# A change to a kernel

A Trainium2 kernel in raw Bass. Each change is traced through the code before it is run; then its result is given, and at the end why.

## The inputs

From the reference program:

~~~python
D_MODEL = 1024
BATCH = 1
SEQ = 1024
DEPTH = 2
DEC_BATCH = 8
DEC_SEQ = 1
PAST_LEN = 1024
PAGE_SIZE = 128
N_A = DEPTH // 2
N_B = DEPTH - N_A
M_HEADS = 4
M_DK = 128
M_DV = 256
M_CHUNK = 64
M_IN = 2 * M_HEADS * M_DK + 2 * M_HEADS * M_DV + 2 * M_HEADS
D_FF = 2816
CONV_W = 3
MLA_HEADS = 16
Q_LORA = 384
KV_LORA = 256
QK_NOPE = 64
QK_ROPE = 32
V_HEAD = 64
ROPE_THETA = 10000.0
Q_BLOCK = 128
ATT_SCALE = (QK_NOPE + QK_ROPE) ** -0.5
EPS = 1e-6
kernel_name = 'yoco_mlstm_mla_convffn_adaln_step'
~~~

The reference program's inputs, by name, type and shape:

~~~text
x_prompt: float32 [1, 1024, 1024]
x_sample: float32 [8, 1, 1024]
state_mlstm_C: float32 [1, 8, 4, 128, 256]
state_mlstm_n: float32 [1, 8, 4, 128]
state_mlstm_m: float32 [1, 8, 4]
state_conv: float32 [2, 8, 2, 2816]
cache_ckv: float32 [80, 128, 256]
cache_kpe: float32 [80, 128, 32]
page_table: int32 [8, 8]
c_prompt: float32 [1, 1024]
c_sample: float32 [8, 1024]
g_norm1: float32 [2, 1024]
g_norm2: float32 [2, 1024]
w_ada: float32 [2, 1024, 6144]
b_ada: float32 [2, 6144]
w_up: float32 [2, 1024, 5632]
w_conv: float32 [2, 3, 2816]
b_conv: float32 [2, 2816]
w_down: float32 [2, 2816, 1024]
w_m_in: float32 [1, 1024, 3080]
b_m_gates: float32 [1, 8]
g_m_head: float32 [1, 4, 256]
w_m_out: float32 [1, 1024, 1024]
g_kv_in: float32 [1024]
w_ada_kv: float32 [1024, 2048]
b_ada_kv: float32 [2048]
w_dkv: float32 [1024, 288]
g_kv: float32 [256]
w_uk: float32 [256, 16, 64]
w_uv: float32 [256, 16, 64]
w_dq: float32 [1, 1024, 384]
g_q: float32 [1, 384]
w_uq: float32 [1, 384, 1536]
w_o: float32 [1, 1024, 1024]
g_final: float32 [1024]
~~~

## The kernel

This version passes the check below. Parts that the changes do not touch are left out, as marked.

~~~python
from contextlib import ExitStack, contextmanager
import concourse.bass as bass
from concourse import mybir
F32 = mybir.dt.float32
F32R = mybir.dt.float32r
I32 = mybir.dt.int32
ALU = mybir.AluOpType
ACT = mybir.ActivationFunctionType
AX = mybir.AxisListType
P = 128
D = 1024
KT = D // P
SEQ = 1024
NS = 8
NT = SEQ + NS
CH = NT // 3
NC9 = NS + 1
HEADS = 4
DV = 256
NCK = SEQ // P
# ... lines 21 to 42 left out
T_HEAD, TPH = 3, 22
T_COLS = T_HEAD + 2
T_N1 = T_HEAD + HEADS * TPH
# ... lines 46 to 129 left out
def program(nc, t, ctx):
# ... lines 131 to 134 left out
    def slot(T):
        s = 3 * (T % 2)
        return ps[:, s:s + 3, 0:CH]
    def flat(T, n, off=0):
        o = 1536 * (T % 2) + off
        return psf[:, o:o + n]
# ... lines 141 to 166 left out
    ident = R("ident", [P, P])
    ones = R("ones", [P, P])
# ... lines 169 to 183 left out
    hs = R("h_tokens", [P, NCK, DV + 1])
# ... lines 185 to 197 left out
    sd, sh, sq2 = R("s_den", [P, 2, NS]), R("s_h", [P, 2, NS]), R("s_sq", [P, 2, NS])
# ... lines 199 to 214 left out
    M = dict(hnh=hnh_m, hnl=hnl_m, qT=nbuf_m[:, 0:NT], kT=nbuf_m[:, NT:2 * NT],
             vT=nbuf_m[:, 2 * NT:4 * NT].rearrange("p (j n) -> p j n", j=2),
             of=nbuf_m[:, 0:2 * NT].rearrange("p (j n) -> p j n", j=2),
             so=nbuf_m[:, 2 * NT:4 * NT].rearrange("p (j n) -> p j n", j=2),
             dm=dm, p=p_, wk=wk, qw=qw, oh=oh, ol=ol, hs=hs, va=va, bc=bc, cs=cs, caug=caug, ns=ns_,
             bs=bs, cols=cols, colh=colh, cmask=cmask, kiw=kiw, prod=prod, vs=vs, sd=sd, sh=sh,
             sq2=sq2, sv=sv, hv=hv, hd=hd, gh=gh, ghl=ghl, bg=bg, m0=m0, mp=mp, g=g_, li=li, lf=lf,
# ... lines 222 to 357 left out
    w_head = sem("w_head")
# ... lines 359 to 364 left out
    full = sem("full")
# ... lines 366 to 383 left out
    samp_dve = sem("samp_dve")
# ... lines 385 to 442 left out
    free = [sem("free0"), sem("free1")]
    kv_loaded = [[sem(f"kv_loaded{b}{s}") for s in range(GS)] for b in range(2)]
    A = Steps(nc.scalar, act_step)
    def fl(eng, T, i=0, tper=0):
        eng.wait_ge(full, T + 1 + i * tper)
    def ev(eng, T, i=0, tper=0):
        eng.wait_ge(free[T % 2], T // 2 + 1 + i * (tper // 2))
    def take(T, i=0, tper=0):
        if not (isinstance(i, int) and T // 2 + i * (tper // 2) == 0):
            nc.tensor.wait_ge(free[T % 2], T // 2 + i * (tper // 2))
# ... lines 453 to 458 left out
    def split_unit(u, i, per, free_fill, tper, n=KT):
        pool, s = nc.gpsimd, ring(u + per)
        pool.wait_ge(w_loaded[u % 2], (u // 2 + 1) * 16 + i * (per // 2 * 16))
        if free_fill is not None:
            fl(pool, free_fill, i, tper)
        for k in range(0, n, 2):
            ins = pool.tensor_tensor(hi[s][:, k:k + 2, :], raw[u % 2][:, k:k + 2, :],
                                     ones[:, :].unsqueeze(1).to_broadcast([P, 2, P]), ALU.mult)
# ... lines 467 to 489 left out
    def pe_ada_unit(a, bank, w):
        for k in range(2):
            kt = 2 * a + k
            q = 32 * (kt % 4)
            mm = nc.tensor.matmul(ps[q:q + 32, bank, :], sc[:, kt * NC9:kt * NC9 + 32],
                                  w[:, 4 * k:4 * k + 4, :].rearrange("p q c -> p (q c)"),
                                  start=(kt < 4), stop=(kt >= 4))
# ... lines 497 to 529 left out
    def pe_up(u, i, per, T, tper, xh, xl, wait_k=None, part_used=None, between=None):
        pe, s = nc.tensor, ring(u + per)
        pe.wait_ge(w_split, u + 1 + i * per)
        take(T, i, tper)
        for kt in range(KT):
            if wait_k is not None:
                pe.wait_ge(hn_ready, wait_k + kt)
            mm = products(lambda c: slot(T)[:, c, :], hi[s][:, kt, :], lo[s][:, kt, :],
                          xh[:, kt, :], xl[:, kt, :], THIRDS, kt == 0, kt == KT - 1)
            if part_used is not None and kt < KT - 1:
                mm.then_inc(part_used, 1)
            if between is not None and kt < KT - 1:
                between(kt)
        mm.then_inc(full, 1)
    def pe_up_two(u, T, xh, xl, wait_k, samples=0):
        pe, s = nc.tensor, (ring(u), ring(u + 1))
        pe.wait_ge(w_split, u + 2)
        for g in range(2):
            take(T + g)
        for kt in range(KT):
            pe.wait_ge(hn_ready, wait_k + max(kt, samples))
            for g in range(2):
                mm = products(lambda c: slot(T + g)[:, c, :], hi[s[g]][:, kt, :], lo[s[g]][:, kt, :],
                              xh[:, kt, :], xl[:, kt, :], THIRDS, kt == 0, kt == KT - 1)
                if kt == KT - 1:
                    mm.then_inc(full, 1)
    def pe_down(us, i, per, T, tper, tiles, tile_ready=None):
        nc.tensor.wait_ge(w_split, us[-1] + 1 + i * per)
        for m in range(KT):
            take(T + m, i, tper)
            for j, (u, (xh, xl)) in enumerate(zip(us, tiles)):
                if m == 0 and tile_ready is not None:
                    tile_ready(j)
                mm = products(lambda c: slot(T + m)[:, c, :], hi[ring(u + per)][:, m, :],
                              lo[ring(u + per)][:, m, :], xh, xl, THIRDS, j == 0, j == len(us) - 1)
            mm.then_inc(full, 1)
    def dve_add_down(T, i, tper, gate, tmp):
        dve = nc.vector
        for m in range(KT):
            fl(dve, T + m, i, tper)
            g = mod[:, gate + m, 0:1]
            v = slot(T + m)
# ... lines 572 to 577 left out
            dve.tensor_tensor(tmp[:, m, :], v[:, 2, SEQ - 2 * CH:CH], mod[:, gate + m, 1:NC9],
                              ALU.mult).then_inc(free[(T + m) % 2], 1)
# ... lines 580 to 582 left out
    def act_squares(n, x_final, B):
        act = nc.scalar
        for k in range(KT):
            x_final(k)
            used = 6 * n + (0 if k < 2 else max(1, k - 2))
            if used:
                act.wait_ge(sq_used, used)
# ... lines 590 to 615 left out
    def pe_total_prompt(n, T, B):
        pe = nc.tensor
        pe.wait_ge(sq_used, 6 * n + 6)
        take(T)
        for a, b in SUMS[:2]:
            pe.matmul(flat(T, b - a, a), ones[:, :], B["acc"][:, a:b], start=True, stop=False)
        pe.wait_ge(sq_ready, 9 * n + 8)
        for a, b in SUMS[:2]:
            pe.matmul(flat(T, b - a, a), ones[:, :], B["sq"][1][:, a:b], start=False, stop=True)
    def pe_total_samples(r, T, B):
        pe = nc.tensor
        pe.wait_ge(ss_ready, r + 1)
        pe.matmul(flat(T, NS, SEQ), ones[:, :], B["acc"][:, SEQ:NT], start=True, stop=True)\
          .then_inc(full, 1)
    def act_rstd(T, width, dst):
        act = nc.scalar
        A.link(act.activation(ln_now[:, :], ones[:, 0:1], ACT.Ln))
        fl(act, T)
        A.link(act.activation(dst, flat(T, NT), ACT.Ln, scale=1.0 / width, bias=eps[:, 0:1]))
        act.activation(dst, dst, ACT.Exp, scale=-0.5).then_inc(free[T % 2], 1)
    def dve_norm_out(n, T, gain, scale_tile, shift_tile, B, S, used=None, keep=False, between=None):
# ... lines 637 to 643 left out
        for k in range(KT + 1):
# ... lines 645 to 649 left out
            if k == (1 if used is None else 4):
# ... lines 651 to 655 left out
                if used is not None:
                    fl(dve, used)
# ... lines 658 to 666 left out
    def act_norm_out(n, shift_tile, B, used=None):
        act = nc.scalar
        for k in range(KT):
            if used is not None and k < KT - 1:
                act.wait_ge(hn_used, k + 1)
            elif used is not None:
                fl(act, used)
            act.wait_ge(xr_ready, 8 * n + k + 1)
            if k >= 2:
                act.wait_ge(hn_ready, 9 * n + k - (used is not None and k <= 4))
# ... lines 677 to 684 left out
    def sp_ffn(U, ada, l, F):
# ... lines 686 to 693 left out
        fl(nc.sync, (T_N1, T_N3)[l])
# ... lines 695 to 717 left out
    def pe_ffn(n, U, T, F, ada):
# ... lines 719 to 733 left out
        def down(i, per, tper, U2, T2):
            pe.wait_ge(h_ready, base + 2 * i)
            pe_down([U2, U2 + 1], i, per, T2, tper, [(hh[:, f, :], hl[:, f, :]) for f in range(2)])
# ... lines 737 to 749 left out
    def conv_tile(S_dve, F, f, i, T, tper, hbase):
# ... lines 751 to 769 left out
        fl(dve, T + 1, i, tper)
        dve.wait_ge(sil_ready, hbase + 2 * i + f + 1)
        dve.tensor_tensor(ht[:, f, :].rearrange("p (c n) -> p c n", n=CH),
                          si[:, :].rearrange("p (c n) -> p c n", n=CH), slot(T + 1),
                          ALU.mult).then_inc(free[(T + 1) % 2], 1)
# ... lines 775 to 778 left out
    def dve_ffn(S, n, layer, T, F, gate, ada):
# ... lines 780 to 783 left out
        def round_(i, tper, T2, first):
            S.done(dve.tensor_copy(F["cwl"][:, :, :], F["cw"][:, bass.ds(2 * i, 2), :]))
            S.link(dve.tensor_copy(F["cbl"][:, :, :, :], F["cb"][:, bass.ds(2 * i, 2), :, :]))
            conv_tile(S, F, 0, i, T2, tper, hbase)
            if ada is not None and first:
                dve_ada_rows(ada, 6)
            if not first:
                dve_add_down(T2 + 2, i, tper, gate, F["tmp"])
# ... lines 792 to 794 left out
            conv_tile(S, F, 1, i, T2 + (2 if first else 10), tper, hbase)
# ... lines 796 to 799 left out
            elif ada is not None:
# ... lines 801 to 810 left out
    def act_ffn(n, layer, T, F):
        act = nc.scalar
        hbase = 22 * layer
        def tile(f, i, T2, tper, first):
            if not first:
                act.wait_ge(cv_ready, hbase + 2 * i + f - 1)
            elif layer:
# ... lines 818 to 820 left out
            fl(act, T2, i, tper)
            act.activation(F["aext"][:, f, 2:].rearrange("p (c n) -> p c n", n=CH), slot(T2), ACT.Copy)\
               .then_inc(free[T2 % 2], 1)
            act.wait_ge(cv_ready, hbase + 2 * i + f + 1)
            act.activation(F["sil"][:, :], F["cv"][:, :], ACT.Silu).then_inc(sil_ready, 1)
            ev(act, T2 + 1, i, tper)
            if not first:
                fl(act, T + 13 - 12, i, 12)
            act.activation(F["hh"][:, f, :], F["htmp"][:, f, :], ACT.Copy).then_inc(hh_ready, 1)
        for f in range(2):
            tile(f, 0, T + 2 * f, 0, True)
        with act.Fori(1, 11) as i:
            for f in range(2):
                tile(f, i, T + 4 + 10 * f - 12, 12, False)
    def head_fill(h):
        if isinstance(h, int) and h == 0:
            return lambda k: T_HEAD + k - (k < 3)
        return lambda k: T_HEAD + k
    def sp_mlstm(M):
        sp = nc.sync
        rows, bc, bs = M["rows"], M["bc"], M["bs"]
        for k in range(4):
            load_unit(U_HEAD + k)
            if k:
                for a in range(2):
                    load_ada(4 * G_HEAD + 2 * (k - 1) + a)
        sp.wait_ge(rows_ready, 1)
        sp.dma_start(t["row_scratch"], rows[:, :, :]).then_inc(scratch, 16)
        sp.dma_start(t["m_prompt"], M["m"][:, SEQ - 1:SEQ]).then_inc(out_done, 16)
        sp.dma_start(t["m_sample"], M["m"][:, SEQ:NT]).then_inc(out_done, 16)
        sp.wait_ge(scratch, 16)
        sp.wait_ge(out_done, 32)
        def head_loads(h):
            rs = t["row_scratch"][bass.ds(h, 1)]
            sp.dma_start(bc[:, :, :], rs[:, 0:2, :].to_broadcast([P, 2, NT])).then_inc(head_loaded, 16)
            sp.dma_start(bs[:, :], rs[:, 2, SEQ:NT].to_broadcast([P, NS])).then_inc(head_loaded, 16)
            sp.dma_start(M["cs"][:, :, :], t["state_C"][bass.ds(h, 1)].rearrange("h b d v -> d (h b) v"))\
              .then_inc(head_loaded, 16)
            sp.dma_start(M["ns"][:, :], t["state_n"][bass.ds(h, 1)].rearrange("h d b -> d (h b)"))\
              .then_inc(head_loaded, 16)
        def head_outs(h):
            sp.dma_start(t["C_prompt"][bass.ds(h, 1)].rearrange("h d v -> d (h v)"), M["caug"][:, 0:DV])\
              .then_inc(head_out, 16)
            sp.dma_start(t["n_prompt"][bass.ds(h, 1)].rearrange("h d v -> d (h v)"), M["caug"][:, DV:DV + 1])\
              .then_inc(head_out, 16)
            sp.dma_start(t["C_sample"][bass.ds(h, 1)].rearrange("h b d v -> d (h b) v"), M["cs"][:, :, :])\
              .then_inc(head_out, 16)
            sp.dma_start(t["n_sample"][bass.ds(h, 1)].rearrange("h d b -> d (h b)"), M["ns"][:, :])\
              .then_inc(head_out, 16)
        def units(h, ks):
            for k in ks:
                load_unit(U_HEAD + k, h, UPH)
        def ada(h, ks):
            for k in ks:
                load_ada(4 * G_HEAD + k, h, 4 * GPH)
        def rest_of_head(h, ks):
            for k in ks:
                units(h, [k])
                ada(h, range(2 * k - 2, 2 * k))
        head_loads(0)
        rest_of_head(0, range(4, 7))
        units(0, [7])
        with sp.Fori(1, HEADS) as h:
            units(h, range(2))
            ada(h, range(2))
            sp.wait_ge(head_free, h)
            head_outs(h - 1)
            sp.wait_ge(head_out, 64 * h)
            head_loads(h)
            rest_of_head(h, range(2, 7))
            units(h, [7])
        sp.wait_ge(head_free, HEADS)
# ... lines 893 to 899 stand in the diff
                at = used0 if isinstance(h, int) and h + shift == 0 else used
                split_unit(U_HEAD + shift * UPH + k, h, UPH, at[k] + shift * TPH, TPH)
        split_unit(0, 0, 0, None, 0)
        split_unit(U_HEAD, 0, 0, None, 0)
        split_unit(U_HEAD + 1, 0, 0, T_GATES, 0)
        units(0, range(2, UPH))
        units(0, range(2), 1)
        with nc.gpsimd.Fori(1, HEADS - 1) as h:
            units(h, range(2, UPH))
            units(h, range(2), 1)
        units(HEADS - 1, range(2, UPH))
    def gate_rows(S, M):
        dve = nc.vector
        g, li, lf, m, b, rows, t3 = M["g"], M["li"], M["lf"], M["m"], M["b"], M["rows"], M["t3"]
        S.done(dve.memset(t3[:, :], 0.0))
        fl(dve, T_GATES)
        v = slot(T_GATES)
        c3 = lambda a: a.rearrange("p (c n) -> p c n", n=CH)
        S.done(dve.tensor_scalar(c3(li[:, :]), v[0:HEADS], M["bg"][:, 0:1], None, ALU.add))
        dve.tensor_copy(c3(g[:, :]), v[64:64 + HEADS]).then_inc(free[T_GATES % 2], 1)
        ev(dve, T_GATES)
        S.link(dve.tensor_scalar(g[:, :], g[:, :], M["bg"][:, 1:2], None, ALU.add))
        S.link(dve.tensor_scalar(lf[:, :], g[:, :], 0.0, None, ALU.min))
        S.done(dve.scalar_tensor_tensor(m[:, :], g[:, :], -1.0, g[:, :], ALU.mult, ALU.max))
        S.sync()
        dve.sem_inc(row_dve, 1)
        dve.wait_ge(row_act, 1)
        S.link(dve.tensor_tensor(lf[:, :], lf[:, :], g[:, :], ALU.subtract))
        S.done(dve.tensor_tensor_scan(m[:, 0:SEQ], lf[:, 0:SEQ], li[:, 0:SEQ], 0.0, ALU.add, ALU.max))
        S.done(dve.tensor_tensor_scan(b[:, 0:SEQ], M["reset"][:, :], lf[:, 0:SEQ], 0.0, ALU.mult, ALU.add))
        S.link(dve.tensor_tensor(b[:, SEQ:NT], lf[:, SEQ:NT], M["m0"][:, :], ALU.add))
        S.link(dve.tensor_tensor(m[:, SEQ:NT], b[:, SEQ:NT], li[:, SEQ:NT], ALU.max))
        S.link(dve.tensor_tensor(rows[:, 0, :], b[:, :], m[:, :], ALU.subtract))
        S.done(dve.tensor_tensor(t3[0:HEADS, :], li[:, 0:SEQ], b[:, 0:SEQ], ALU.subtract))
        S.done(dve.memset(M["mp"][:, 0:1], 0.0))
        ck = lambda a: a.rearrange("p (c n) -> p c n", n=P)
        S.done(dve.tensor_copy(M["mp"][:, 1:NCK], ck(m[:, 0:SEQ])[:, 0:NCK - 1, P - 1]))
        S.link(dve.tensor_copy(rows[:, 1, SEQ:NT], rows[:, 0, SEQ:NT]))
        S.done(dve.tensor_tensor(ck(rows[:, 1, 0:SEQ]), ck(rows[:, 0, 0:SEQ]),
                                 M["mp"][:, :].unsqueeze(2).to_broadcast([HEADS, NCK, P]), ALU.add))
        S.done(dve.tensor_tensor(rows[:, 0, SEQ:NT], li[:, SEQ:NT], m[:, SEQ:NT], ALU.subtract))
        S.done(dve.tensor_tensor(ck(g[:, 0:SEQ]), ck(t3[0:HEADS, :]),
                                 ck(rows[:, 0, 0:SEQ])[:, :, P - 1:P].to_broadcast([HEADS, NCK, P]),
                                 ALU.add))
        S.sync()
        dve.sem_inc(row_dve, 1)
        fl(dve, T_COLS)
        dve.tensor_copy(M["cols"][:, :, :, :].rearrange("p h q c -> p c q h"),
                        flat(T_COLS, SEQ).rearrange("p (c q z) -> p c q z", c=NCK, z=32)[:, :, 0:3, 0:HEADS])\
           .then_inc(free[T_COLS % 2], 1)
    def act_rows(M, second):
        act = nc.scalar
        g, m, rows, t3 = M["g"], M["m"], M["rows"], M["t3"]
        if not second:
            act.wait_ge(row_dve, 1)
            A.link(act.activation(g[:, :], m[:, :], ACT.Exp, scale=-1.0))
            act.activation(g[:, :], g[:, :], ACT.Ln, bias=1.0).then_inc(row_act, 1)
            return
        act.wait_ge(row_dve, 2)
        A.done(act.activation(rows[:, 1, :], rows[:, 1, :], ACT.Exp))
        A.done(act.activation(rows[:, 0, SEQ:NT], rows[:, 0, SEQ:NT], ACT.Exp))
# ... lines 961 to 965 left out
    def pe_mlstm(M):
# ... lines 967 to 969 left out
        qT, kT, vT, va, p_, wk, qw, ca, hs = (M[n] for n in ("qT", "kT", "vT", "va", "p", "wk", "qw", "caug", "hs"))
        ck = lambda a, c: a[:, c * P:(c + 1) * P]
        def cols():
            pe.wait_ge(rows_ready, 1)
            take(T_COLS)
            for c in range(NCK):
                mm = pe.transpose(flat(T_COLS, 96, c * P), M["t3"][:, c * P:(c + 1) * P], ident[0:96, 0:96])
            mm.then_inc(full, 1)
        def head(h):
            T = head_fill(h)
            for k in range(4):
                if k or not isinstance(h, int):
                    pe_up(U_HEAD + k, h, UPH, T(k), TPH, hnh, hnl)
                if isinstance(h, int) and k == 2:
                    cols()
                if k == 3:
                    pe_ada_turn(G_HEAD, 6, h, GPH)
                pe_ada_units(G_HEAD + k // 2, range(2 * (k % 2), 2 * (k % 2) + 2), 6 + k // 2, h, GPH,
                             G_HEAD if k == 0 else None)
            for k, src in ((4, kT[:, :]), (5, vT[:, 0, :]), (6, vT[:, 1, :])):
                ev(pe, T(k - 3), h, TPH)
                take(T(k), h, TPH)
                for c in range(NCK):
                    mm = pe.transpose(flat(T(k), P, c * P), ck(src, c), ident[:, :])
                if k == 6:
                    for j in range(2):
                        mm = pe.transpose(flat(T(6), P, 1024 + j * P)[0:NS], vT[:, j, SEQ:NT], ident[:, :])
                mm.then_inc(full, 1)
            ev(pe, T(0), h, TPH)
            take(T(7), h, TPH)
            for c in range(NCK):
                mm = pe.matmul(flat(T(7), P, c * P), ck(kT, c), ck(qT, c), start=True, stop=True)
            mm.then_inc(full, 1)
            pe_ada_turn(G_HEAD + 1, 7, h, GPH)
            def chunk(c):
                if c == 0:
                    for k in (4, 5, 6, 7):
                        ev(pe, T(k), h, TPH)
                    pe.wait_ge(qw_ready, 1 + h)
                    take(T(9), h, TPH)
                if c >= 2:
                    pe.wait_ge(h_free, c - 1 + 8 * h)
                H = flat(T(9), DV + 1, 512 * (c % 2))
                pe.matmul(H, ck(p_, c), va[:, c, :], start=True, stop=False)
                pe.wait_ge(c_upd, 1 + c + 8 * h)
                pe.matmul(flat(T(9), DV + 1, 1024), wk[:, c, :], va[:, c, :], start=True, stop=True)\
                  .then_inc(c_full, 1)
                mm = pe.matmul(H, ck(qw, c), ca[:, :], start=False, stop=True)
                mm.then_inc(full if c == NCK - 1 else h_full, 1)
            def sample_rows(g):
                pe.wait_ge(samp_dve, 1 + g + 5 * h)
                for b in range(4):
                    bb = 4 * g + b
                    mm = pe.matmul(flat(T(11), DV, b * DV), ident[0:NS, bb:bb + 1].to_broadcast([NS, P]),
                                   M["vs"][:, :], start=True, stop=True)
                mm.then_inc(samp_pe, 1)
            def sample_products():
                pe.wait_ge(samp_dve, 4 + 5 * h)
                pe.matmul(flat(T(11), NS, 1024), ones[:, :], M["prod"][:, :], start=True, stop=True)
                for j in range(2):
                    for b in range(NS):
                        o = 1024 + NS + j * NS + b
# ... lines 1032 to 1037 stand in the diff
            def beside_o1(kt):
                if kt in (0, 2):
                    if kt == 0:
                        take(T(11), h, TPH)
# ... lines 1042 to 1063 stand in the diff
                    lambda j: pe.wait_ge(hho_ready, 1 + j + 2 * h))
            pe_ada_turn(G_HEAD + 2, 6, h, GPH)
        head(0)
        with pe.Fori(1, HEADS) as h:
            head(h)
    def act_mlstm(M):
        act = nc.scalar
        act_rows(M, False)
        def head(h):
            T = head_fill(h)
            c3 = lambda a: a.rearrange("p (c n) -> p c n", n=CH)
            def evac(k, dst, func=ACT.Copy, **kw):
                fl(act, T(k), h, TPH)
                act.activation(c3(dst), slot(T(k)), func, **kw).then_inc(free[T(k) % 2], 1)
            evac(0, M["qT"][:, :], scale=float(P) ** -0.5)
            if isinstance(h, int):
                act_rows(M, True)
            evac(1, M["kT"][:, :])
            evac(2, M["vT"][:, 0, :])
            evac(3, M["vT"][:, 1, :])
            act.wait_ge(dm_ready, 1 + h)
            act.activation(M["dm"][:, :, :], M["dm"][:, :, :], ACT.Exp).then_inc(decay_ready, 1)
            fl(act, T(4), h, TPH)
            for c in range(NCK):
                ins = act.activation(M["wk"][:, c, :], flat(T(4), P, c * P), ACT.Copy,
                                     scale=M["colh"][:, 1, c:c + 1])
                if c < NCK - 1:
                    A.done(ins)
                else:
                    ins.then_inc(free[T(4) % 2], 1)
            act.wait_ge(head_loaded, 64 + 64 * h)
            for b in range(NS):
                ins = act.activation(M["cs"][:, b, :], M["cs"][:, b, :], ACT.Copy,
                                     scale=M["bc"][:, 1, SEQ + b:SEQ + b + 1])
                if b < NS - 1:
                    A.done(ins)
                else:
                    ins.then_inc(cs_scaled, 1)
            for c in range(NCK):
                if c == NCK - 2:
                    evac(8, M["so"][:, 0, :], ACT.Sigmoid)
                if c < NCK - 1:
                    act.wait_ge(h_full, c + 1 + 7 * h)
                else:
                    fl(act, T(9), h, TPH)
                A.link(act.activation(M["hs"][:, c, 0:DV], flat(T(9), DV, 512 * (c % 2)), ACT.Square,
                                      accum_out=M["hv"][:, 0, c:c + 1]))
                act.activation(M["hs"][:, c, :], flat(T(9), DV + 1, 512 * (c % 2)), ACT.Copy)\
                   .then_inc(h_free, 1)
            act.activation(M["hv"][:, 1, :], M["hv"][:, 0, :], ACT.Sqrt, scale=1.0 / DV)\
               .then_inc(hsq_ready, 1)
# ... lines 1115 to 1123 stand in the diff
        head(0)
        with A.loop(1, HEADS, M["act_per"]) as h:
            head(h)
    def dve_mlstm(S, M):
        dve = nc.vector
        gate_rows(S, M)
        ev(dve, T_COLS)
        def head(h):
            T = head_fill(h)
            bc, colh, caug, cs, ns = M["bc"], M["colh"], M["caug"], M["cs"], M["ns"]
            dve.wait_ge(head_loaded, 64 + 64 * h)
            S.link(dve.tensor_copy(colh[:, :, :], M["cols"][:, bass.ds(h, 1), :, :]))
            S.done(dve.memset(M["va"][:, :, DV:DV + 1], 1.0))
            dve.memset(caug[:, :], 0.0).then_inc(c_upd, 1)
            for c in range(NCK):
                ins = dve.scalar_tensor_tensor(M["dm"][:, c, :], bc[:, 0, c * P:(c + 1) * P],
                                               colh[:, 0, c:c + 1], M["cmask"][:, :], ALU.add, ALU.min)
                if c < NCK - 1:
                    S.done(ins)
                else:
                    ins.then_inc(dm_ready, 1)
            ev(dve, T(0), h, TPH)
            dve.tensor_tensor(M["qw"][:, :], M["qT"][:, 0:SEQ], bc[:, 1, 0:SEQ], ALU.mult)\
               .then_inc(qw_ready, 1)
            ev(dve, T(1), h, TPH)
            q_s, k_s = M["qT"][:, SEQ:NT], M["kT"][:, SEQ:NT]
            S.done(dve.tensor_tensor(M["kiw"][:, :], k_s, bc[:, 0, SEQ:NT], ALU.mult))
            S.link(dve.tensor_tensor(ns[:, :], ns[:, :], bc[:, 1, SEQ:NT], ALU.mult))
            S.link(dve.tensor_tensor(ns[:, :], ns[:, :], M["kiw"][:, :], ALU.add))
            S.done(dve.tensor_tensor(M["prod"][:, :], ns[:, :], q_s, ALU.mult))
            dve_ada_rows(G_HEAD, 6, h, GPH)
            dve_ada(G_HEAD, 6, h, GPH)
            dve_ada_rows(G_HEAD + 1, 7, h, GPH)
            for j in range(2):
                fl(dve, T(5 + j), h, TPH)
                if j:
                    dve.tensor_copy(M["vs"][:, :], flat(T(6), DV, 1024)[0:NS]).then_inc(samp_dve, 1)
                dve.tensor_copy(M["va"][:, :, j * P:(j + 1) * P],
                                flat(T(5 + j), SEQ).rearrange("p (c n) -> p c n", n=P))\
                   .then_inc(free[T(5 + j) % 2], 1)
            fl(dve, T(7), h, TPH)
            dve.wait_ge(decay_ready, 1 + h)
            dve.tensor_tensor(M["p"][:, :], flat(T(7), SEQ), M["dm"][:, :, :].rearrange("p c n -> p (c n)"),
                              ALU.mult).then_inc(free[T(7) % 2], 1)
            dve_ada(G_HEAD + 1, 7, h, GPH)
            for c in range(NCK):
                dve.wait_ge(c_full, c + 1 + 8 * h)
                dve.wait_ge(c_upd, c + 1 + 8 * h)
                if c < NCK - 1:
                    dve.wait_ge(h_full, c + 1 + 7 * h)
                else:
                    fl(dve, T(9), h, TPH)
                    dve.wait_ge(h_free, NCK + 8 * h)
                w = bc[:, 1, (c + 1) * P - 1:(c + 1) * P]
                dve.scalar_tensor_tensor(caug[:, :], caug[:, :], w, flat(T(9), DV + 1, 1024),
                                         ALU.mult, ALU.add)\
                   .then_inc(c_upd if c < NCK - 1 else free[T(9) % 2], 1)
            dve.wait_ge(cs_scaled, 1 + h)
            for g in range(2):
                dve.wait_ge(samp_pe, 1 + g + 3 * h)
                for b in range(4):
                    bb = 4 * g + b
                    ins = dve.scalar_tensor_tensor(cs[:, bb, :], flat(T(11), DV, b * DV),
                                                   M["kiw"][:, bb:bb + 1], cs[:, bb, :], ALU.mult, ALU.add)
                    if b < 3:
                        S.done(ins)
                    else:
                        ins.then_inc(samp_dve, 1)
            S.sync()
            dve.sem_inc(samp_dve, 1)
            hs, hd, hv = M["hs"], M["hd"], M["hv"]
            S.link(dve.scalar_tensor_tensor(hd[:, 0, :], hs[:, :, DV], -1.0, hs[:, :, DV], ALU.mult, ALU.max))
            S.link(dve.tensor_tensor(hd[:, 0, :], hd[:, 0, :], colh[:, 2, :], ALU.max))
            S.link(dve.reciprocal(hd[:, 1, :], hd[:, 0, :]))
            dve.wait_ge(hsq_ready, 1 + h)
            S.link(dve.tensor_tensor(hv[:, 1, :], hv[:, 1, :], hd[:, 1, :], ALU.mult))
            dve.tensor_tensor(hv[:, 1, :], hv[:, 1, :], hv[:, 1, :], ALU.mult).then_inc(hvar_ready, 1)
            dve.wait_ge(hdev_ready, 1 + h)
            S.link(dve.reciprocal(hd[:, 0, :], hv[:, 2, :]))
            S.link(dve.tensor_tensor(hd[:, 0, :], hd[:, 0, :], hd[:, 1, :], ALU.mult))
            dve.tensor_tensor(hs[:, :, 0:DV], hs[:, :, 0:DV],
                              hd[:, 0, :].unsqueeze(2).to_broadcast([P, NCK, DV]), ALU.mult)\
               .then_inc(hs_ready, 1)
            dve.wait_ge(samp_pe, 3 + 3 * h)
            sd, sh = M["sd"], M["sh"]
            S.link(dve.tensor_copy(sd[:, 1, :], flat(T(11), NS, 1024)))
            S.link(dve.scalar_tensor_tensor(sd[:, 0, :], sd[:, 1, :], -1.0, sd[:, 1, :], ALU.mult, ALU.max))
            S.link(dve.tensor_tensor(sd[:, 0, :], sd[:, 0, :], M["bs"][:, :], ALU.max))
            S.link(dve.reciprocal(sd[:, 1, :], sd[:, 0, :]))
            S.link(dve.tensor_tensor(sh[:, :, :], flat(T(11), 2 * NS, 1024 + NS)
# ... lines 1214 to 1220 stand in the diff
            dve.reciprocal(sd[:, 1, :], M["sv"][:, 1, :]).then_inc(free[T(11) % 2], 1)
            ev(dve, T(11), h, TPH)
# ... lines 1223 to 1239 stand in the diff
            dve_ada_rows(G_HEAD + 2, 6, h, GPH)
            dve.sem_inc(head_free, 1)
            dve.wait_ge(a_free, G_HEAD + 2 + h * GPH)
            dve_add_down(T(14), h, TPH, GT1, M["tmp"])
            dve_ada(G_HEAD + 2, 6, h, GPH)
        head(0)
        with S.loop(1, HEADS, M["dve_per"]) as h:
            head(h)
    HALVES = [(0, 512), (512, 1024)]
    ROWS = [slice(0, 104), slice(0, P)]
    MAX_ROWS = [slice(0, 96), slice(0, P)]
    AUG = [slice(96, 104), slice(32, 40)]
    ROT = [slice(64, 96), slice(0, 32)]
    HALF = [slice(0, 64), slice(64, P)]
    def ring_slot(step, n=SEQ, off=0):
        o = 1024 * (AT[step] % 3) + off
        return psf[:, o:o + n]
    def ring_take(step):
        F = AT[step]
        if F >= 3:
            nc.tensor.wait_ge(ring_free[F % 3], F // 3)
    def filled(eng, step):
        eng.wait_ge(ring_full, AT[step] + 1)
    def emptied(eng, step):
        eng.wait_ge(ring_free[AT[step] % 3], AT[step] // 3 + 1)
    def later(h, j):
        return 7 * h + j - 1
    def probabilities(N, h, j):
        return N["p0"][h % 2][:, :] if j == 0 else N["pr"][later(h, j) % 2][:, 0:SEQ - j * P]
    def unit_slot(name):
        return name[2] + 1 if name[0] == "out" else 0
    def unit_rows(name, tile):
        return tile[:, 0:2, :] if name[0] == "values" else tile[:, :, :]
    def split_rows(name, tile):
        return tile[:, name[2]:4:2, :] if name[0] == "values" else tile[:, :, :]
    def pool_split(name, after):
        pool, u, s = nc.gpsimd, U_PAIR + UNIT_AT[name], unit_slot(name)
        h_, l_, r_ = split_rows(name, hi[s]), split_rows(name, lo[s]), unit_rows(name, raw[u % 2])
        n = 2 if name[0] == "values" else KT
        pool.wait_ge(w_loaded[u % 2], (u // 2 + 1) * 16)
        if after is not None:
            filled(pool, after)
        pool.tensor_tensor(h_, r_, ones[:, :].unsqueeze(1).to_broadcast([P, n, P]), ALU.mult).then_inc(w_head, 1)
        pool.wait_ge(w_head, u + 1)
        pool.tensor_tensor(l_, r_, h_.bitcast(F32), ALU.subtract).then_inc(w_split, 1)
    def split_done(eng, name):
        eng.wait_ge(w_split, U_PAIR + UNIT_AT[name] + 1)
    def pool_attention(L, N):
        pool = nc.gpsimd
        fl(pool, T_DQ + 2)
        pool_split(("heads", 0), None)
        pool.wait_ge(lat_split, 2)
        pool.wait_ge(out_done, 16 * 6)
        cos = L["cos"]
        split_done(pool, ("heads", 0))
        def one(tile, r):
            n = r.stop - r.start
            v = ones[r, :].unsqueeze(1).to_broadcast([n, NCK, P])
            pool.tensor_tensor(tile[r, :].rearrange("p (t q) -> p t q", q=P), v, v, ALU.mult).then_inc(rows_set, 1)
        def zero(tile, r):
            pool.tensor_tensor(tile[r, :], cos[r, 0:SEQ], cos[r, 0:SEQ], ALU.subtract).then_inc(rows_set, 1)
# ... lines 1301 to 1353 left out
    def ident_row(r):
        return ones[r, :].unsqueeze(1).to_broadcast([r.stop - r.start, NCK, P])
# ... lines 1356 to 1363 left out
    def sp_mla():
# ... lines 1365 to 1367 left out
        for pos, name in enumerate(SPLIT_UNITS):
# ... lines 1369 to 1371 left out
            elif name[0] == "values":
# ... lines 1373 to 1378 left out
    def pe_latent(B, L):
# ... lines 1380 to 1384 left out
        for r, T, sums in ((3, T_CKN, L["ck_sum"]), (4, T_QN, L["cq_sum"])):
            pe.wait_ge(ss_ready, r + 1)
            take(T)
            for a, b in SUMS:
                mm = pe.matmul(flat(T, b - a, a), ones[:, :], sums[:, a:b], start=True, stop=True)
            mm.then_inc(full, 1)
# ... lines 1391 to 1412 left out
    def act_latent_raw(T, raw_, tiles):
        act = nc.scalar
        for k in range(tiles):
            fl(act, T + k)
            act.activation(raw_[:, k, :].rearrange("p (c n) -> p c n", n=CH), slot(T + k), ACT.Copy)\
               .then_inc(free[(T + k) % 2], 1)
# ... lines 1419 to 1424 left out
    def dve_latent(S, B, L):
        dve = nc.vector
        T = T_DKV + 2
        cos, sin, ta, tb = L["cos"], L["sin"], L["ta0"], L["tb0"]
        c3 = lambda a: a.rearrange("p (c n) -> p c n", n=CH)
        def rope_products():
            S.done(dve.tensor_tensor(c3(ta[64:96, :]), slot(T)[64:96], c3(cos[64:96, :]), ALU.mult))
            dve.tensor_tensor(c3(tb[64:96, :]), slot(T)[96:128], c3(sin[96:128, :]), ALU.mult)\
               .then_inc(free[T % 2], 1)
# ... lines 1434 to 1447 left out
    def pe_attention(L, N):
# ... lines 1449 to 1454 left out
        def sums(h):
# ... lines 1456 to 1459 left out
            for half in range(2):
                mm = pe.matmul(ring_slot(step, 512)[HALF[half]], ones[:, 0:64], tiles[:, :, half, :],
                               start=True, stop=True)
            mm.then_inc(ring_full, 1)
        def projection(step, part, p):
# ... lines 1465 to 1468 left out
            for kt in range(n):
                if step[0] == "rope" and kt == 1 and p:
                    sums(2 * p - 1)
                mm = products(lambda c: ring_slot(step, 512, 512 * c), hi[0][:, 3 * part + kt, :],
                              lo[0][:, 3 * part + kt, :], xh[:, kt, :], xl[:, kt, :], HALVES, kt == 0, kt == n - 1)
            mm.then_inc(ring_full, 1)
        def samples(p):
            if p:
                pe.wait_ge(o_free, 2 * p - 1)
            for part in range(2):
                for kt in range(3):
                    mm = products(lambda c: ps[:, 6, NS * part:NS * part + NS], hi[0][:, 3 * part + kt, :],
                                  lo[0][:, 3 * part + kt, :], cqh[:, kt, :], cql[:, kt, :], [(SEQ, NT)],
                                  kt == 0, kt == 2)
            mm.then_inc(smp_full, 1)
        def values(i, f):
# ... lines 1485 to 1487 left out
            for j in range(2 * f, 2 * f + 2):
                tk = slice(j * P, (j + 1) * P)
                for kt in range(2):
                    for p_, (a, b) in enumerate(((ckh, hi), (ckh, lo), (ckl, hi))):
                        mm = pe.matmul(ring_slot(step, 2 * P, (j % 2) * 2 * P), a[:, kt, tk],
                                       b[0][:, 2 * kt:2 * kt + 2, :].rearrange("p k c -> p (k c)"),
                                       start=(kt + p_ == 0), stop=(kt == 1 and p_ == 2))
# ... lines 1495 to 1515 left out
        def turn(h):
# ... lines 1517 to 1519 left out
            pe.transpose(ring_slot(step, P)[0:NCK], N["nm"][:, h % 2, :], ident[:, :]).then_inc(ring_full, 1)
# ... lines 1521 to 1569 left out
        for p in range(PAIRS):
# ... lines 1571 to 1574 left out
            for step in merged_fills(p) + score_fills(p, 0) + score_fills(p, 1):
                if step[0] == "max":
                    maxima(*step[1:])
                elif step[0] == "values":
                    values(*step[1:])
                elif step[0] == "out":
                    out(*step[1:])
                elif step[0] == "turn":
                    turn(*step[1:])
                elif step[0] == "scores":
                    scores(*step[1:])
                elif step[0] == "product":
# ... lines 1587 to 1595 left out
    def act_attention(L, N):
# ... lines 1597 to 1603 left out
        act.activation(N["id_r"][:, :], ident[:, :], ACT.Copy).then_inc(att_const, 1)
# ... lines 1605 to 1609 left out
        def exps(h):
            for j in range(NCK):
# ... lines 1612 to 1615 left out
                elif later(h, j) >= 2:
# ... lines 1617 to 1647 left out
    def dve_attention(S, L, N):
# ... lines 1649 to 1719 left out
        def evict(step):
# ... lines 1721 to 1726 left out
            elif step[0] == "turn":
                e = step[1] % 2
                filled(dve, step)
                dve.tensor_tensor(qh[e][AUG[e], :].rearrange("p (t q) -> p t q", q=P),
                                  ring_slot(step, P)[0:NCK].unsqueeze(1).to_broadcast([NCK, NCK, P]),
                                  ident[0:NCK, 0:NCK].unsqueeze(2).to_broadcast([NCK, NCK, P]),
                                  ALU.mult).then_inc(ring_free[F % 3], 1)
            elif step[0] == "out":
# ... lines 1735 to 1738 left out
            elif step[0] == "sums":
                row_inverse(step[1])
                normalize(step[1])
            elif step[0] == "convert":
# ... lines 1743 to 1764 left out
    def sp_samples(Z):
# ... lines 1766 to 1788 left out
        fl(sp, TS["q_latent",])
        for m in range(KT // 2):
            sp.dma_start(wo_half[:, :, m * P:(m + 1) * P], t["ada_units"][NMOD + m]).then_inc(wo_loaded, 16)
        fl(sp, TS["rotated", 0])
# ... lines 1793 to 1799 left out
    def pe_samples(Z, L, N):
        pe = nc.tensor
        for j in range(2):
            mm = pe.transpose(ps[0:NS, 7, j * P:(j + 1) * P], L["cks"][:, j, :], ident[:, :])
# ... lines 1804 to 1806 left out
        T = TS["q_latent",]
        take(T)
# ... lines 1809 to 1812 left out
        mm.then_inc(full, 1)
        ev(pe, T)
        T = TS["q_turned",]
        take(T)
        for r in range(4):
            for a in range(2):
                mm = pe.transpose(flat(T, P, (4 * a + r) * P), Z["qx"][:, (2 * r + a) * P:(2 * r + a + 1) * P],
                                  ident[:, :])
        mm.then_inc(full, 1)
        def keys(b, s, a):
# ... lines 1823 to 1825 left out
            take(T)
            for g in range(NCK):
                mm = pe.transpose(flat(T, P, g * P), Z["kc"][b][s][g // 4][:, g % 4, a * P:(a + 1) * P], ident[:, :])
            mm.then_inc(full, 1)
        def rotated(b):
            T = TS["rotated", b]
            take(T)
            for g in range(NCK):
                mm = pe.transpose(flat(T, P, g * P), Z["kp"][b][:, g, :, :].rearrange("p s r -> p (s r)"), ident[:, :])
            mm.then_inc(full, 1)
        def scores(b):
# ... lines 1837 to 1841 left out
            take(T)
# ... lines 1843 to 1852 left out
            mm.then_inc(full, 1)
        def probs(b):
            T = TS["probs", b]
            ev(pe, TS["scores", b])
            take(T)
            for g in range(NCK):
                pe.transpose(flat(T, P, g * P), Z["pr"][:, g * P:(g + 1) * P], ident[:, :])
            pe.matmul(flat(T, P, SEQ)[0:NS], Z["pr"][:, SEQ:SEQ + 1].to_broadcast([P, NS]), ident[:, :],
                      start=True, stop=True).then_inc(full, 1)
# ... lines 1862 to 1871 left out
        def o_turned(b):
            pe.wait_ge(z_ol, b + 1)
            for a in range(2):
                mm = pe.transpose(ps[:, 6 + b, Z_OT + a * P:Z_OT + (a + 1) * P], Z["ol"][:, a * P:(a + 1) * P],
                                  ident[:, :])
# ... lines 1877 to 1902 left out
        for half in range(2):
            for kt in range(KT):
                w = wo_half[:, kt, :] if half == 0 else wo_pairs[kt // 2][:, kt % 2, :]
                mm = pe.matmul(ps[QUARTER[kt % 4], 7 - half, :], Z["at"][:, kt * NS:kt * NS + 32], w,
                               start=(kt < 4), stop=(kt >= 4))
# ... lines 1908 to 1913 left out
    def turned_copy(eng, name, Z):
        T = TS[name]
        fl(eng, T)
        dst = Z["kT"][:, 0:SEQ] if name[0] == "rotated" else Z["cT"][name[2]][:, name[3], 0:SEQ]
        ins = eng.tensor_copy(dst, flat(T, SEQ)) if eng is nc.vector else eng.activation(dst, flat(T, SEQ), ACT.Copy)
        ins.then_inc(free[T % 2], 1)
    def act_samples(Z):
        act = nc.scalar
        def exps(b):
            T = TS["scores", b]
            act.wait_ge(z_nm, b + 1)
            act.activation(Z["pr"][:, :], flat(T, SEQ + 1), ACT.Exp, bias=Z["nm"][:, b:b + 1],
                           accum_out=Z["rs"][:, b:b + 1]).then_inc(free[T % 2], 1)
        act.wait_ge(sq_used, 6 * 3 + 6)
        for b in range(2):
            if b:
                fl(act, TS["scores", 0])
# ... lines 1931 to 1940 left out
    def dve_samples(S, Z, L, N):
# ... lines 1942 to 1950 left out
        T = TS["q_latent",]
        fl(dve, T)
        dve.tensor_copy(Z["qx"][:, :], flat(T, SEQ)).then_inc(free[T % 2], 1)
        T = TS["q_turned",]
        fl(dve, T)
        v = flat(T, SEQ).rearrange("p (a h w) -> p a h w", a=2, h=MH)[:, :, :, 0:NS]
        S.done(dve.tensor_copy(Z["ql"][:, 0, 0:NS, :].rearrange("p b h -> p h b"), v[:, 0]))
        dve.tensor_copy(Z["ql"][:, 1, 0:NS, :].rearrange("p b h -> p h b"), v[:, 1]).then_inc(free[T % 2], 1)
# ... lines 1959 to 1966 left out
        def maximum(b):
            T = TS["scores", b]
            fl(dve, T)
            dve.tensor_reduce(Z["nm"][:, b:b + 1], flat(T, SEQ + 1), AX.X, ALU.max, negate=True).then_inc(z_nm, 1)
        def turned_probs(b):
            T = TS["probs", b]
            fl(dve, T)
            if b:
                dve.wait_ge(z_pv, 1)
            S.done(dve.tensor_tensor(Z["prn"][:, :].rearrange("p (s h) -> p s h", s=GS),
                                     flat(T, P, SEQ)[0:NS].rearrange("p (s h) -> p s h", s=GS),
                                     ident[0:NS, GS * b:GS * b + GS].unsqueeze(2).to_broadcast([NS, GS, 32]),
                                     ALU.mult))
            S.link(dve.reciprocal(Z["ri"][:, b:b + 1], Z["rs"][:, b:b + 1]))
            dve.tensor_copy(Z["prT"][:, :, :].rearrange("p g h -> p (g h)"), flat(T, SEQ)).then_inc(free[T % 2], 1)
# ... lines 1982 to 2030 left out
    def _(sp):
        for dst, name in ((sc[:, 0:KT * NC9].rearrange("p (k c) -> p k c", c=NC9), "c"), (b_ada, "b_ada"), (gn, "gains"), (ident, "ident"), (cmask, "cmask"),
# ... lines 2033 to 2132 left out
    def _(dve):
        S = Steps(dve, dve_step)
        dve.memset(eps[:, :], EPS).then_inc(ones_ready, 1)
        dve.memset(ones[:, :], 1.0).then_inc(ones_ready, 1)
        dve.memset(sc[:, KT * NC9:], 0.0).then_inc(ones_ready, 1)
        dve.wait_ge(s_const, 10 * 16)
        S.link(dve.tensor_tensor(sel[:, :], ident[:, 0:NC9], ident[:, 32:32 + NC9], ALU.add))
        S.link(dve.tensor_tensor(sel[:, :], sel[:, :], ident[:, 64:64 + NC9], ALU.add))
        S.link(dve.tensor_tensor(sel[:, :], sel[:, :], ident[:, 96:96 + NC9], ALU.add))
# ... lines 2142 to 2173 left out
def kernel(**a):
# ... lines 2175 to 2212 left out
    for i in range(4):
        for pp in range(2):
            hs = slice(4 * i + 2 * pp, 4 * i + 2 * pp + 2)
            n = wuq[:, :, hs, 0:64].reshape(3, 128, 128)
            r = wuq[:, :, hs, 64:96].reshape(3, 128, 64)
            s = _np.concatenate([wuq[:, :, hs, 80:96], wuq[:, :, hs, 64:80]], axis=3).reshape(3, 128, 64)
            r = _np.concatenate([r, s], axis=2)
            uk = wuk[:, :, hs].reshape(2, 128, 128)
            units.append(tr(_np.concatenate([n, r, uk], axis=0), (1, 0, 2))[None])
            uv = _np.zeros((1, 128, 8, 128), f32)
            uv[0, :, 0:2] = tr(wuv[:, :, hs].reshape(2, 128, 128), (1, 0, 2))
# ... lines 2224 to 2236 left out
    reset = _np.ones((4, 1024), f32)
# ... lines 2238 to 2244 left out
    arrays = {
# ... lines 2246 to 2257 left out
        "ident": _np.eye(128, dtype=f32), "reset": reset,
# ... lines 2259 to 2285 left out
~~~

## The check

Each version is built for the chip and then run in the instruction-level simulator with its race detector on. The run must end, and the outputs must be finite and agree with the reference within bounds. A version can fail by a data race, a semaphore race, a deadlock, NaN or inf, wrong values, a read of memory that it has not written, or a refusal by the build. The simulator fills memory that was never written with NaN and refuses most reads of bytes that still belong to an earlier tile.

## Change 1, to the kernel above

~~~diff
--- before.py
+++ after.py
@@ -893,7 +893,7 @@
         head_outs(HEADS - 1)
         sp.wait_ge(head_out, 64 * HEADS)
     def pool_mlstm():
-        used = [T_HEAD + f for f in (10 - TPH, -1, 0, 1, 3, 2, 8, 9)]
+        used = [T_HEAD + f for f in (11 - TPH, -1, 0, 1, 3, 2, 8, 9)]
         used0 = [None, T_GATES, head_fill(0)(0), head_fill(0)(1), head_fill(0)(3), head_fill(0)(2)] + used[6:]
         def units(h, ks, shift=0):
             for k in ks:
@@ -1032,6 +1032,12 @@
                         mm = pe.matmul(flat(T(11), 1, o), M["cs"][:, b, j * P:(j + 1) * P],
                                        qT[:, SEQ + b:SEQ + b + 1], start=True, stop=True)
                 mm.then_inc(samp_pe, 1)
+            def sample_squares():
+                pe.wait_ge(samp_dve, 5 + 5 * h)
+                for j in range(2):
+                    mm = pe.matmul(flat(T(11), NS, 1024 + 64), ones[:, :], M["sq2"][:, j, :],
+                                   start=(j == 0), stop=(j == 1))
+                mm.then_inc(full, 1)
             def beside_o0(kt):
                 if kt:
                     chunk(kt - 1)
@@ -1042,22 +1048,19 @@
                     sample_rows(kt // 2)
                 elif kt == 4:
                     sample_products()
+                elif kt == 6:
+                    sample_squares()
             pe_up(U_HEAD + 4, h, UPH, T(8), TPH, hnh, hnl, between=beside_o0)
             pe_ada_units(G_HEAD + 2, range(2), 6, h, GPH, G_HEAD + 1)
             chunk(NCK - 2)
             chunk(NCK - 1)
             pe_up(U_HEAD + 5, h, UPH, T(10), TPH, hnh, hnl, between=beside_o1)
             pe_ada_units(G_HEAD + 2, range(2, 4), 6, h, GPH)
-            pe.wait_ge(samp_dve, 5 + 5 * h)
-            for j in range(2):
-                mm = pe.matmul(flat(T(11), NS, 1024 + 64), ones[:, :], M["sq2"][:, j, :],
-                               start=(j == 0), stop=(j == 1))
-            mm.then_inc(full, 1)
             pe.wait_ge(hs_ready, 1 + h)
             for j in range(2):
-                take(T(12 + j), h, TPH)
+                take(T(13 - j), h, TPH)
                 for c in range(NCK):
-                    mm = pe.transpose(flat(T(12 + j), P, c * P), hs[:, c, j * P:(j + 1) * P], ident[:, :])
+                    mm = pe.transpose(flat(T(13 - j), P, c * P), hs[:, c, j * P:(j + 1) * P], ident[:, :])
                 mm.then_inc(full, 1)
             pe_down([U_HEAD + 6, U_HEAD + 7], h, UPH, T(14), TPH,
                     [(M["oh"][:, j, :], M["ol"][:, j, :]) for j in range(2)],
@@ -1115,9 +1118,10 @@
             act.wait_ge(hvar_ready, 1 + h)
             act.activation(M["hv"][:, 2, :], M["hv"][:, 1, :], ACT.Sqrt, bias=eps[:, 0:1])\
                .then_inc(hdev_ready, 1)
-            evac(10, M["so"][:, 1, :], ACT.Sigmoid)
             act.wait_ge(samp_var, 1 + h)
             act.activation(M["sv"][:, 1, :], M["sv"][:, 0, :], ACT.Sqrt).then_inc(samp_dev, 1)
+            fl(act, T(11), h, TPH)
+            act.activation(c3(M["so"][:, 1, :]), slot(T(10)), ACT.Sigmoid).then_inc(free[T(10) % 2], 1)
             for j in range(2):
                 act.wait_ge(of_ready, j + 1 + 2 * h)
                 act.activation(M["oh"][:, j, :], M["of"][:, j, :], ACT.Copy).then_inc(oh_ready, 1)
@@ -1214,7 +1218,7 @@
                                      .rearrange("p (j b) -> p j b", b=NS),
                                      sd[:, 1:2, :].to_broadcast([P, 2, NS]), ALU.mult))
             dve.tensor_tensor(M["sq2"][:, :, :], sh[:, :, :], sh[:, :, :], ALU.mult).then_inc(samp_dve, 1)
-            fl(dve, T(11), h, TPH)
+            fl(dve, T(10), h, TPH)
             dve.tensor_scalar(M["sv"][:, 0, :], flat(T(11), NS, 1024 + 64), 1.0 / DV, EPS, ALU.mult, ALU.add)\
                .then_inc(samp_var, 1)
             dve.wait_ge(samp_dev, 1 + h)
@@ -1223,17 +1227,18 @@
             S.link(dve.tensor_tensor(sh[:, :, :], sh[:, :, :], sd[:, 1:2, :].to_broadcast([P, 2, NS]), ALU.mult))
             S.link(dve.tensor_copy(M["ghl"][:, :], M["gh"][:, bass.ds(h, 1), :]))
             for j in range(2):
-                of, T2 = M["of"], T(12 + j)
+                of, T2 = M["of"], T(13 - j)
                 ev(dve, T(8 + 2 * j), h, TPH)
                 S.done(dve.scalar_tensor_tensor(of[:, j, SEQ:NT], sh[:, j, :], M["ghl"][:, j:j + 1],
                                                 M["so"][:, j, SEQ:NT], ALU.mult, ALU.mult))
-                fl(dve, T2, h, TPH)
+                fl(dve, T(12 + j), h, TPH)
                 dve.scalar_tensor_tensor(of[:, j, 0:SEQ], flat(T2, SEQ), M["ghl"][:, j:j + 1],
                                          M["so"][:, j, 0:SEQ], ALU.mult, ALU.mult)\
                    .then_inc(free[T2 % 2], 1)
                 ev(dve, T2, h, TPH)
                 S.sync()
                 dve.sem_inc(of_ready, 1)
+            for j in range(2):
                 dve.wait_ge(oh_ready, j + 1 + 2 * h)
                 dve.tensor_tensor(M["ol"][:, j, :], M["of"][:, j, :], M["oh"][:, j, :].bitcast(F32),
                                   ALU.subtract).then_inc(hho_ready, 1)
~~~

### Trace

**Step 1, the hunks in order.**
- `pool_mlstm`: first entry of `used` goes from fill offset 10-TPH to 11-TPH; semaphore `full`, weight ring.
- `pe_mlstm`: new `sample_squares`; waits `samp_dve`, writes fill T(11) at columns 1088..1095, increments `full`.
- `beside_o1`: calls it at kt 6. The old block after `pe_up` goes, with its wait. The two h transposes target T(13), then T(12).
- `act_mlstm`: the evacuation of T(10) moves behind `samp_dev` and waits for `full` of T(11).
- `dve_mlstm`: `sv` waits for fill T(10); the output loop reads T(13-j) and waits for T(12+j); the `ol` subtraction gets its own loop.

**Step 2, numbers for head 0.** `head_fill(0)` gives T(8)=11, T(9)=12, T(10)=13, T(11)=14, T(12)=15, T(13)=16, T(14)=17. Even fills use banks 0-2, odd fills banks 3-5. TPH is 22, so each later head keeps parity and adds 22 to `full` and 11 to each `free`. With `fl` waiting for `full >= T+1`, chunk 7 leaves `full` at 13.

**Step 3, the order of increments on `full`.** Is each waiter matched to the right event? At kt 6 `sample_squares` increments to 14, and the last matmul of kt 7 in `pe_up` to 15. The call is reachable, since `between(kt)` runs for kt < 7. DVE's `fl(dve, T(10))` waits for 14: the squares. ACT's `fl(act, T(11))` waits for 15: the complete o1 product. The Trainium skill's page "TensorE: Matmul & The Clock Gate" says matmuls complete in program order, so 15 covers all of kt 0..7. In head 2 the same pair is 58 and 59, in head 3 80 and 81.

**Step 4, can PE at kt 6 wait for ever?** It needs `samp_dve >= 5+5h`. DVE gives 1 with `vs`, 2 and 3 after the two row groups, 4 by `sem_inc`, 5 with `sq2`. The row groups need `samp_pe` 1 and 2, from kt 0 and 2. Before `sq2` DVE also waits for `hsq_ready`, `hdev_ready` and `samp_pe >= 3`. The last comes from `sample_products` at kt 4, which itself waits for `samp_dve` 4; that increment precedes the `hd` work. ACT sets `hsq_ready` after the eight chunks, all issued before this `pe_up`, and `hdev_ready` after `hvar_ready` without touching T(10). Nothing in the chain needs kt 7, so there is no cycle here.

**Step 5, PSUM contents at kt 6.** T(10) is accumulating in banks 3-5. The squares write `flat(T(11), NS, 1088)`, bank 2, columns 64-71, with `start=(j == 0)`. The skill's page "PSUM — Partial Sum Buffer" says a starting matmul clears bits over its own 2 KiB bank only; banks 3-5 keep theirs. In bank 2 the products' data stays, and those groups are complete. Could DVE still be reading bank 2? Its reads are the copy into `sd` and the product into `sh`, both under `S.link` and ahead of `sq2`, whose completion gives 5. `take(T(11))` ran at kt 0, so the slot is owned. The operands `ones` and `sq2` are in SBUF, as the old block had them.

**Step 6, ACT after its move.** Now: `hdev_ready`, wait `samp_var`, Sqrt to `samp_dev`, wait 15, Sigmoid from slot 1 with an increment of `free[1]`. `samp_var` comes from DVE after `full` 14. DVE then waits for `samp_dev` and frees T(11). Neither side waits for `free[1]` of T(10) in that stretch. The write to `so[:, 1, :]` overlays `vT[:, 1, :]`, last read by the T(6) transposes, long behind. DVE reads `so[:, 1, :]` after `ev(dve, T(10))`, `free[1] >= 7`; fills 1,3,5,7,9,11,13 make seven, and the seventh is this Sigmoid.

**Step 7, swapped transposes.** j=0: `take(T(13))` waits `free[0] >= 8`, fills 0 to 14, the eighth being the `sd` reciprocal of T(11). That reciprocal follows the `sv` read of bank 2 through `samp_var` and `samp_dev`. The transposes write banks 0-1 and set `full` to 16. j=1: `take(T(12))` waits `free[1] >= 7`, the Sigmoid, which may still be reading banks 3-5 while j=0 runs in 0-1: different banks. `full` becomes 17. `pe_down` then takes T(14) at `free[1] >= 8` and T(15) at `free[0] >= 9`.

**Step 8, DVE's loop.** j=0 waits `fl(T(12))`, 16, and reads T(13), holding columns 0..127 of `hs`: matches j. It increments `free[0]` to 9, and `ev(T(13))` asks 16//2+1 = 9. j=1 waits 17, reads T(12), increments `free[1]` to 8, and `ev` asks 15//2+1 = 8. For head 1 all `free` targets gain 11. The data halves and `ghl[:, j]` stay paired.

**Step 9, the split of the `ol` loop.** ACT copies `of[:, j]` to `oh[:, j]` after `of_ready` j+1+2h; DVE later subtracts after `oh_ready` j+1+2h. While ACT copies j=0, DVE writes `of[:, 1]`: disjoint columns. PE waits on `hho_ready` 1+j+2h, incremented in order of j. DVE's `ol` write against the previous head's down matmuls is behind `dve_add_down`, which waits for all eight of their fills. The number of `S.done`/`S.link` calls is unchanged, and ACT's moved activation was never a counted step, so `dve_per` and `act_per` need no change.

**Step 10, other readers of fill 10.** Which waits meant "o1 product finished"? Pool's unit 0 of the next head overwrites a ring entry after that fill. The new entry is T_HEAD+11-22, plus shift 22, so 14, waiting for 15: all of unit 5's matmuls. Head 3 does not split next-head units. `used0` takes `used[6:]`, which is unchanged: fills 8 and 9. Those two are untouched, as neither 8 nor 9 moved.

**Step 11, a place out of sight.** The pool's split of the first FFN units after head 3 is left out. Were one of them gated by offset 10 of the last head, it would now pass one kt early. The printed lines do not settle that.

**Step 12, write-after-read on `sq2`, `sv`, `of`.** The next `sq2` write is one head later, behind DVE's own wait for 14. `of[:, 0]` overlays `qT`, whose last reader is `sample_products`, closed by `samp_pe >= 3`. `of[:, 1]` overlays `kT`, read last by scores and T(4) transposes, earlier than `full` 13.

**Step 13, weighing.** Every swapped fill number has its counterpart changed, counts agree with parity, and no wait cycle appears. The riskiest new access is ACT reading T(10) while `full` has been bumped early by the squares; `fl(act, T(11), h, TPH)` closes it. What remains is the unseen FFN split gate. The forecast is a pass.

Verdict before the run: it passes the check (chance of passing: 86 in 100).

### Result

The version passed the check.

## Why change 1 passed

A near version failed with a data race:

~~~text
RaceCondition: Single-core race (core 0)
WRITE(w_hi1_53) without proper synchronization with prior op READ(w_hi1_53) which is PE instruction #675, but this WRITE is only synchronized with PE instructions through #669.
Prior Instruction I-5662 :  PE Matmult out=[dt.float32@ps_set+2560:[[4096, 128], [1, 344]]] in=[dt.float32r@hn_rest_m_72_set+7912:[[8256, 128], [1, 344]], dt.float32r@w_hi1_53_set+896:[[1024, 128], [1, 128]]] start_tensor_calc=False stop_tensor_calc=False tile_size=(128, 128) tile_position=(0, 0) 
[cut]
~~~

From that version to this one:

~~~diff
--- before.py
+++ after.py
@@ -894,5 +894,5 @@
         sp.wait_ge(head_out, 64 * HEADS)
     def pool_mlstm():
-        used = [T_HEAD + f for f in (10 - TPH, -1, 0, 1, 3, 2, 8, 9)]
+        used = [T_HEAD + f for f in (11 - TPH, -1, 0, 1, 3, 2, 8, 9)]
         used0 = [None, T_GATES, head_fill(0)(0), head_fill(0)(1), head_fill(0)(3), head_fill(0)(2)] + used[6:]
         def units(h, ks, shift=0):
~~~

The easiest place to break was a reader of `full` that meant "unit 5's product is finished". `sample_squares` now increments `full` after kt 6, ahead of the increment that ends the o1 product. For head 0 the squares bring `full` to 14 and the product brings it to 15.

Pool's split of the next head's unit 0 is gated by the first entry of `used`. With `11 - TPH` and the shift of TPH this is fill 14, so `fl` waits for 15, after kt 7. With `10 - TPH` it waits for 14, which the squares satisfy.

The near version's message fits that. The prior read is of `w_hi1_53_set+896`, and 896 is 7 times 128, so kt 7. Its output `ps_set+2560` is 1536 + 1024, the last third of the odd slot that T(10) uses. The write is ordered only through PE #669, while the read is #675. The writer is not named; it is likely Pool's `tensor_tensor` into `hi[s]`, since the one differing line gates that split.

The deciding rule comes from the code: `full` is a count, and a threshold means whichever PE increment reaches it. ACT and DVE were renumbered to match: `fl(act, T(11), h, TPH)` and `fl(dve, T(10), h, TPH)`.

On a chip. No chip run of this version is shown, and a pass in the simulator leaves that open.

The trace in hindsight. The forecast was right. Step 10 decided it: it looked for other readers of fill 10 and found the Pool gate, now waiting for 15. Steps 3 and 6 did the same for DVE and ACT, and steps 7 and 8 for the swapped fills; their counts of 7, 8 and 9 on `free` recount correctly.

Step 11 rested on left-out lines; the pass shows that no unseen FFN gate causes a race the detector sees.

To carry over. When an increment of a shared counting semaphore is moved ahead of another, list every engine that waits on either count, including weight prefetch gates written as offsets in a table, and check which event each threshold now means.
